# A change to a kernel

A Trainium2 kernel in Tile for eight cores. Each change is traced through the code before it is run; then its result is given, and at the end why.

## The inputs

From the reference program:

~~~python
D_MODEL = 1024
BATCH = 1
SEQ = 1024
DEPTH = 1
CHUNK = 64
HEAD_DIM = 64
N_HEADS_A = 8
N_HEADS_B = 8
WIDTH_A = N_HEADS_A * HEAD_DIM
WIDTH_B = N_HEADS_B * HEAD_DIM
LEFT_CHUNKS = 8
BAND = (LEFT_CHUNKS + 1) * CHUNK
REL_CLIP = 256
N_REL = 2 * REL_CLIP + 1
SB_BLOCK = 128
D_FF = -(-8 * D_MODEL // (3 * 256)) * 256
IN_COLS = 3 * WIDTH_A + 3 * WIDTH_B + 2 * D_MODEL
DEEPNORM_ALPHA = (2 * DEPTH) ** 0.25
DEEPNORM_BETA = (8 * DEPTH) ** -0.25
LN_EPS = 1e-5
kernel_name = "hybrid_chunk_relbias_stickbreaking_deepnorm"
_drawn_inputs = setup_float32
def setup_float32(seed: int = 0) -> dict:
    key = jax.random.key(0)
    ks = jax.random.split(key, 16)
    D = D_MODEL
    x = jax.random.normal(ks[0], (BATCH, SEQ, D), jnp.float32)
    w_in = jax.random.normal(ks[1], (DEPTH, D, IN_COLS), jnp.float32) * D ** -0.5
    col_scale = jnp.concatenate([
        jnp.ones((2 * WIDTH_A,)), jnp.full((WIDTH_A,), DEEPNORM_BETA),
        jnp.ones((2 * WIDTH_B,)), jnp.full((WIDTH_B,), DEEPNORM_BETA),
        jnp.ones((2 * D,))]).astype(jnp.float32)
    w_in = w_in * col_scale
    b_gate = 0.01 * jax.random.normal(ks[2], (DEPTH, 2 * D), jnp.float32)
    rel_bias = 0.1 * jax.random.normal(ks[3], (DEPTH, N_HEADS_A, N_REL), jnp.float32)
    w_proj_a = jax.random.normal(ks[4], (DEPTH, WIDTH_A, D), jnp.float32) * WIDTH_A ** -0.5
    w_proj_b = jax.random.normal(ks[5], (DEPTH, WIDTH_B, D), jnp.float32) * WIDTH_B ** -0.5
    w_out = jax.random.normal(ks[6], (DEPTH, D, D), jnp.float32) * (D ** -0.5 * DEEPNORM_BETA)
    ln1_g = 1.0 + 0.02 * jax.random.normal(ks[7], (DEPTH, D), jnp.float32)
    ln1_b = 0.02 * jax.random.normal(ks[8], (DEPTH, D), jnp.float32)
    w_ffn_in = jax.random.normal(ks[9], (DEPTH, D, 2 * D_FF), jnp.float32) * D ** -0.5
    w_ffn_out = jax.random.normal(ks[10], (DEPTH, D_FF, D), jnp.float32) * (D_FF ** -0.5 * DEEPNORM_BETA)
    ln2_g = 1.0 + 0.02 * jax.random.normal(ks[11], (DEPTH, D), jnp.float32)
    ln2_b = 0.02 * jax.random.normal(ks[12], (DEPTH, D), jnp.float32)
    return {"x": x, "w_in": w_in, "b_gate": b_gate, "rel_bias": rel_bias,
            "w_proj_a": w_proj_a, "w_proj_b": w_proj_b, "w_out": w_out,
            "ln1_g": ln1_g, "ln1_b": ln1_b, "w_ffn_in": w_ffn_in,
            "w_ffn_out": w_ffn_out, "ln2_g": ln2_g, "ln2_b": ln2_b}
def setup_float32(seed=0):
    import zlib
    import numpy as np
    out = dict(_drawn_inputs(seed))
    spreads = {}
    factors = {'b_gate': 64.0,
     'rel_bias': 8.0,
     'w_proj_a': 3.309,
     'ln1_g': 2.749,
     'ln1_b': 2.86,
     'ln2_g': 7.991,
     'ln2_b': 8.159}
    for name, (base, spread) in spreads.items():
        noise = np.random.default_rng([zlib.crc32(name.encode()), seed]).standard_normal(out[name].shape)
        drawn = base * np.exp(spread * noise) if base else spread * noise
        out[name] = __import__('jax').numpy.asarray(drawn.astype(out[name].dtype))
    for name, factor in factors.items():
        out[name] = (out[name] * factor).astype(out[name].dtype)
    return out
def setup_inputs():
    return {k: jnp.asarray(v).astype(jnp.bfloat16) for k, v in setup_float32(0).items()}
~~~

## The kernel

This version passes the check below.

~~~python
from concourse import mybir
import concourse.bass as bass
from concourse.libnrt import PhysicalAddress, get_dma_mask_from_physical, logical_to_physical_core_id
from concourse.kernels.custom_comms.operand import DstId, remote_transfer
NODE = 128
ALPHA = 2.0 ** 0.25
EPS = 1e-5
NEG = -1e30
DEPTH = 3
def input_shard_spec():
    return {"w_ffn_out": (None, "hbm", None)}
def plan(node):
    return [logical_to_physical_core_id(l, node, trn_type="TRN2") for l in range(NODE)]
def p2p(tc, cc, sem, sends_of, cap=16):
    for arm in tc.SwitchCoreId([mybir.EngineType.Pool], n=4 * NODE):
        phys = plan(arm.node_id_4 & 1)
        lg = arm.logical % NODE
        rank = lg % 8
        me = phys[lg]
        sends = sends_of(rank)
        taken = 0
        trs = []
        per = min(cap, 16 // max(1, len(sends)))
        for (d, s, o) in sends:
            pd = phys[lg - rank + d]
            free = get_dma_mask_from_physical(me, pd) & ~taken
            mine = [e for e in range(16) if free >> e & 1][:per]
            assert len(mine) == per, (hex(free), per)
            m = sum(1 << e for e in mine)
            taken |= m
            pa = PhysicalAddress.from_phys(pd)
            trs.append(remote_transfer(dst_ids=[DstId(rid=pa.rid, pnc=pa.pnc)], dma_engine_mask=m,
                                       remote_sem=sem.sem, src=s, dst=o))
        if trs:
            cc.remote_dma_fused(trs)
def kernel(tc, ins, outs):
    nc = tc.nc
    bf = mybir.dt.bfloat16
    f32 = mybir.dt.float32
    A = mybir.AluOpType
    F = mybir.ActivationFunctionType
    out = outs[0]
    G = [list(range(8))]
    x, w_in = ins["x"], ins["w_in"]
    pid = nc.partition_id()
    half = pid % 2
    import contextlib
    es = contextlib.ExitStack()
    with es:
        big = es.enter_context(tc.sbuf_pool(name="big", bufs=1))
        one = es.enter_context(tc.sbuf_pool(name="one", bufs=1))
        wk = es.enter_context(tc.sbuf_pool(name="wk", bufs=2))
        psp = es.enter_context(tc.psum_pool(name="psp", bufs=6))
        psb = es.enter_context(tc.psum_pool(name="psb", bufs=1))
        dram = es.enter_context(tc.tile_pool(name="dram", bufs=1, space=bass.MemoryType.DRAM))
        BT = dict(xs="b0", fi1="b0", xT="b1", fi2="b1", wg0="b2", fo0="b2", wg1="b3", fo1="b3", wp="b4", fin0="b4",
                  wo="b5", fin1="b5", fi0="b6")
        def btile(name):
            return big.tile([128, 8, 1024], bf, name=name, tag=BT[name])
        def ps(shape, dt=f32, name="ps"):
            t = psp.tile([128, 512 if dt == f32 else 1024], dt, name=name, tag="ps")
            if len(shape) == 2:
                return t[:, 0:shape[1]]
            return t[:, 0:shape[1] * shape[2]].rearrange("p (a b) -> p a b", a=shape[1])
        ident = one.tile([128, 128], bf, name="ident")
        nc.gpsimd.memset(ident[:], 1.0)
        nc.gpsimd.affine_select(out=ident[:], in_=ident[:], compare_op=A.is_equal, fill=0.0, base=0,
                                pattern=[[-1, 128]], channel_multiplier=1)
        tri = one.tile([128, 128], bf, name="tri")
        nc.gpsimd.memset(tri[:], -1.0)
        nc.gpsimd.affine_select(out=tri[:], in_=tri[:], compare_op=A.is_ge, fill=0.0, base=0,
                                pattern=[[-1, 128]], channel_multiplier=1)
        dmask = one.tile([128, 128], bf, name="dmask")
        nc.gpsimd.memset(dmask[:], NEG)
        nc.gpsimd.affine_select(out=dmask[:], in_=dmask[:], compare_op=A.is_ge, fill=0.0, base=0,
                                pattern=[[-1, 128]], channel_multiplier=1)
        nones = one.tile([128, 128], bf, name="nones")
        nc.gpsimd.memset(nones[:], -1.0)
        id64 = one.tile([128, 64], f32, name="id64")
        nc.vector.tensor_copy(id64[:], ident[:, 0:64])
        onesf = one.tile([128, 128], f32, name="onesf")
        nc.vector.memset(onesf[:], 1.0)
        avg = one.tile([128, 1], bf, name="avg")
        nc.vector.memset(avg[:], 1.0 / 1024)
        mhalf = one.tile([128, 1], f32, name="mhalf")
        nc.vector.memset(mhalf[:], -0.5)
        es.enter_context(tc.manual_schedule(engines={mybir.EngineType.PE, mybir.EngineType.Activation,
                                                     mybir.EngineType.DVE, mybir.EngineType.Pool}))
        hist = []
        def wdma(o, i):
            d = nc.sync.dma_start(out=o, in_=i)
            if len(hist) >= DEPTH:
                tc.add_manual_dep(d.ins, hist[-DEPTH].ins.name,
                                  mybir.DependencyInfo(mybir.DependencyClass.Sync, mybir.DependencyReason.DATA),
                                  reason="throttle")
            hist.append(d)
        warm = one.tile([128, 512], bf, name="warm", tag="h")
        nc.vector.memset(warm[:], 0.0)
        pwm = ps([128, 512], name="pwm")
        for _ in range(4):
            nc.tensor.matmul(pwm, warm[:, 0:128], warm[:], start=True, stop=True)
        xs = btile("xs")
        xT = btile("xT")
        nc.vector.memset(xT[:, :, 0:1], 0.0)
        rrow = one.tile([1, 768], bf, name="rrow", tag="snd")
        rtmp = one.tile([1, 513], bf, name="rtmp", tag="sp1_0")
        vec = one.tile([32, 128], bf, name="vec")
        wqkv = one.tile([128, 3, 8, 2, 64], bf, name="wqkv", tag="wqkv")
        hk = one.tile([128, 640], bf, name="hk")
        nc.scalar.dma_start(out=rtmp[:], in_=ins["rel_bias"][0, bass.ds(pid, 1), :])
        def ldx(b):
            nc.sync.dma_start(out=xs[:, b, :], in_=x[0, b * 128:(b + 1) * 128, :])
        def ldw(j):
            for ab in range(2):
                nc.sync.dma_start(out=wqkv[:, j, :, ab, :],
                                  in_=w_in[0, :, bass.ds(pid * 64 + (ab * 3 + j) * 512, 64)].rearrange("(k p) n -> p k n", p=128))
        ldx(0); ldx(1); ldw(0); ldx(2); ldx(3); ldw(1); ldx(4); ldx(5); ldw(2); ldx(6); ldx(7)
        qA = one.tile([128, 1024], bf, name="qA", tag="qA")
        qB = one.tile([128, 1024], bf, name="qB", tag="qB")
        kA = one.tile([128, 1024], bf, name="kA")
        kB = one.tile([128, 1024], bf, name="kB")
        RB = [one.tile([128, 512], bf, name=f"RB{i}") for i in range(7)]
        nc.vector.memset(qB[0:64, :], 0.0)
        nc.vector.memset(qA[64:128, :], 0.0)
        nc.vector.memset(kA[64:128, :], 0.0)
        nc.vector.memset(kB[0:64, :], -1.0)
        nc.vector.tensor_copy(rrow[:, 0:384], rtmp[:, 129:513])
        nc.vector.tensor_copy(rrow[:, 384:768], rtmp[:, 512:513].to_broadcast([1, 384]))
        src = rrow[:]
        nc.gpsimd.dma_start(out=vec[0:16, :], in_=ins["b_gate"][0, :].rearrange("(k p) -> k p", p=128))
        nc.gpsimd.dma_start(out=vec[16:24, :], in_=ins["ln1_g"][0, :].rearrange("(k p) -> k p", p=128))
        nc.gpsimd.dma_start(out=vec[24:32, :], in_=ins["ln1_b"][0, :].rearrange("(k p) -> k p", p=128))
        nc.gpsimd.dma_start(out=hk[:], in_=bass.AP(tensor=src.tensor, offset=src.offset, ap=[src.ap[0], [1, 128], [1, 640]]))
        nc.gpsimd.memset(hk[0:64, 0:64], NEG)
        nc.gpsimd.memset(hk[64:128, 576:640], NEG)
        wg = [btile("wg0"), btile("wg1")]
        for j in range(2):
            for k in range(8):
                wdma(wg[j][:, k:k + 1], w_in[0, k * 128:(k + 1) * 128, 3072 + j * 1024:4096 + j * 1024].rearrange("(k p) n -> p k n", p=128))
        wp = btile("wp")
        for j, n in enumerate(("w_proj_a", "w_proj_b")):
            for hh in range(0, 8, 2):
                wdma(wp[j * 64:(j + 1) * 64, hh:hh + 2], ins[n][0, hh * 64:hh * 64 + 128, :].rearrange("(h p) n -> p h n", p=64))
        wo = btile("wo")
        for k in range(8):
            wdma(wo[:, k:k + 1], ins["w_out"][0, k * 128:(k + 1) * 128, :].rearrange("(k p) n -> p k n", p=128))
        GRP = [4, 4, 3]
        fi = []
        fiT = []
        for gI in range(3):
            t = btile(f"fi{gI}")
            fiT.append(t)
            n = GRP[gI] * 128
            v = t[:].rearrange("p (t k) n -> p t (k n)", t=2).rearrange("p t (k n) -> p t k n", k=8)
            for tt in range(2):
                for k in range(0, 8, 2):
                    wdma(v[:, tt, k:k + 2, 0:n],
                         ins["w_ffn_in"][0, k * 128:k * 128 + 256, bass.ds(half * 1408 + (tt * 2816 + gI * 512), n)].rearrange("(k p) n -> p k n", p=128))
            fi.append(v)
        g2 = one.tile([128, 512], bf, name="g2")
        b2 = one.tile([128, 512], bf, name="b2")
        for t, n in ((g2, "ln2_g"), (b2, "ln2_b")):
            for j in range(2):
                wdma(t[j * 64:(j + 1) * 64, :], ins[n][0:1, j * 512:(j + 1) * 512].to_broadcast([64, 512]))
        fo = [btile("fo0"), btile("fo1")]
        def U_fo():
            mark = one.tile([1, 1], bf, name="mark")
            nc.gpsimd.tensor_copy(mark[:], wg[0][0:1, 0, 0:1])
            nc.gpsimd.tensor_copy(mark[:], wg[1][0:1, 0, 0:1])
            for k in range(11):
                wdma(fo[k // 8][:, k % 8:k % 8 + 1], ins["w_ffn_out"][0, k * 128:(k + 1) * 128, :].rearrange("(k p) n -> p k n", p=128))
        V = one.tile([128, 8, 128], bf, name="V")
        PIECES = [(0, 512), (512, 768), (768, 1024)]
        rcvs = {}
        dg = one.tile([128, 2, 64], f32, name="dg")
        nc.gpsimd.memset(dg[:], 0.0)
        x1s = [None, qA[:].rearrange("p (a k r) -> p a k r", a=2, k=8)]
        xrs = []
        for c in range(2):
            xr = one.tile([128, 8, 128], bf, name=f"xr{c}")
            nc.vector.memset(xr[:, :, 64:128], 0.0)
            xrs.append(xr)
        xo = one.tile([128, 8, 2, 64], bf, name="xo")
        ax = one.tile([128, 8, 2, 64], f32, name="ax")
        gt = one.tile([128, 16, 2, 64], bf, name="gt")
        vT = one.tile([128, 32], f32, name="vT")
        bgh = one.tile([128, 16], f32, name="bgh")
        g1x = one.tile([128, 8, 64], bf, name="g1x")
        b1x = one.tile([128, 8, 64], bf, name="b1x")
        def U_vec():
            pvec = ps([128, 32], bf, "pvec")
            nc.tensor.transpose(pvec[:], vec[:], ident[0:32, 0:32])
            nc.vector.tensor_copy(vT[:], pvec[:])
            nc.vector.tensor_scalar(bgh[:], vT[:, 0:16], 0.5, None, op0=A.mult)
            nc.gpsimd.tensor_copy(g1x[:], vT[:, 16:24].unsqueeze(2).to_broadcast([128, 8, 64]))
            nc.gpsimd.tensor_copy(b1x[:], vT[:, 24:32].unsqueeze(2).to_broadcast([128, 8, 64]))
        def U_x(b, act):
            pt = ps([128, 8, 128], bf, "xtp")
            for k in range(8):
                nc.tensor.transpose(pt[:, k, :], xs[:, b, k * 128:(k + 1) * 128], ident[:])
            if act is None:
                nc.vector.tensor_copy(xT[:, 0:5, b * 128:(b + 1) * 128], pt[:, 0:5])
                nc.scalar.copy(xT[:, 5:8, b * 128:(b + 1) * 128], pt[:, 5:8])
            else:
                (nc.scalar.copy if act else nc.vector.tensor_copy)(xT[:, :, b * 128:(b + 1) * 128], pt[:])
        pqs = {}
        def U_q(h, part=None):
            if part != 1:
                pqs[h] = ps([128, 512], name="pq")
            pq = pqs[h]
            w = slice(0, 512) if part is None else slice(part * 256, part * 256 + 256)
            for k in range(8):
                nc.tensor.matmul(pq[:, w], wqkv[:, 0, k].rearrange("p a n -> p (a n)"), xT[:, k, h * 512 + w.start:h * 512 + w.stop], start=k == 0, stop=k == 7)
            if part != 0:
                sl = slice(h * 512, (h + 1) * 512)
                nc.scalar.activation(qA[0:64, sl], pq[0:64], F.Copy, scale=0.125)
                nc.scalar.activation(qB[64:128, sl], pq[64:128], F.Copy, scale=0.125)
        def U_k(h):
            sl = slice(h * 512, (h + 1) * 512)
            pk = ps([128, 512], name="pk")
            for k in range(8):
                nc.tensor.matmul(pk[:], wqkv[:, 1, k].rearrange("p a n -> p (a n)"), xT[:, k, sl], start=k == 0, stop=k == 7)
            nc.vector.tensor_copy(kA[0:64, sl], pk[0:64])
            nc.scalar.copy(kB[64:128, sl], pk[64:128])
        pvs = {}
        def U_v(h, part, act):
            if part == 0:
                pvs[h] = ps([128, 4, 128], name="pv")
            pv = pvs[h]
            for b in range(part * 2, part * 2 + 2):
                for k in range(8):
                    r0 = (h * 4 + b) * 128
                    nc.tensor.matmul(pv[:, b, :], xT[:, k, r0:r0 + 128], wqkv[:, 2, k].rearrange("p a n -> p (a n)"), start=k == 0, stop=k == 7)
            if part == 1:
                (nc.scalar.copy if act else nc.vector.tensor_copy)(V[:, h * 4:(h + 1) * 4, :], pv[:])
        def U_own(c):
            nc.vector.tensor_copy(xo[:, :, c, :], xT[:, :, bass.ds(pid * 64 + c * 512, 64)])
            nc.vector.tensor_scalar(ax[:, :, c, :], xo[:, :, c, :], ALPHA, None, op0=A.mult)
        sp = {}
        def U_z(c, kb):
            q0, q1 = max(kb * 128, c * 512), c * 512 + 512
            pz = ps([128, 512], name="pz")[:, 0:q1 - q0]
            diag = kb * 128 >= c * 512
            nc.tensor.matmul(pz, kB[:, kb * 128:(kb + 1) * 128], qB[:, q0:q1], start=True, stop=not diag)
            if diag:
                nc.tensor.matmul(pz[:, 0:128], ident[:], dmask[:], start=False, stop=True)
            t = one.tile([128, q1 - q0], bf, name=f"sp{c}_{kb}", tag=f"sp{c}_{kb}")
            nc.scalar.activation(t[:], pz, F.Softplus)
            sp[c, kb] = t
        st_ = {}
        def U_As(b):
            k0 = max(0, b - 4)
            n = b + 1 - k0
            S = psb.tile([128, 1024], f32, name="S", tag="S")
            w0 = min(512, n * 128)
            nc.tensor.matmul(S[:, 0:w0], qA[:, b * 128:(b + 1) * 128], kA[:, k0 * 128:k0 * 128 + w0], start=True, stop=True)
            if n == 5:
                nc.tensor.matmul(S[:, 512:640], qA[:, b * 128:(b + 1) * 128], kA[:, k0 * 128 + 512:k0 * 128 + 640], start=True, stop=True)
            W = n * 128
            S2 = wk.tile([128, 640], f32, name="S2")
            mx = wk.tile([128, 1], f32, name="mx")
            nc.vector.tensor_tensor_reduce(S2[:, 0:W], S[:, 0:W], hk[:, 0:W][:, ::-1], 1.0, -3e38, A.add, A.max, mx[:])
            nmx = wk.tile([128, 1], f32, name="nmx")
            nc.vector.tensor_scalar(nmx[:], mx[:], -1.0, None, op0=A.mult)
            st_[b] = (k0, n, W, S2, nmx)
        def U_Ae(b):
            k0, n, W, S2, nmx = st_[b]
            P = wk.tile([128, 640], bf, name="P")
            sm = wk.tile([128, 1], f32, name="sm")
            nc.scalar.activation(P[:, 0:W], S2[:, 0:W], F.Exp, bias=nmx[:], accum_out=sm[:])
            st_[b] = (k0, n, W, P, sm)
        def U_An(b):
            k0, n, W, P, sm = st_[b]
            rs = wk.tile([128, 1], f32, name="rs")
            nc.vector.reciprocal(rs[:], sm[:])
            nc.vector.tensor_scalar(P[:, 0:W], P[:, 0:W], rs[:], None, op0=A.mult)
        def U_At(b):
            k0, n, W, P, sm = st_[b]
            pT = ps([128, 1024], bf, "pT")
            for j in range(n):
                nc.tensor.transpose(pT[:, j * 128:(j + 1) * 128], P[:, j * 128:(j + 1) * 128], ident[:])
            PT = wk.tile([128, 640], bf, name="PT")
            nc.vector.tensor_copy(PT[:, 0:W], pT[:, 0:W])
            st_[b] = (k0, n, PT)
        acc_ = {}
        OTs = {}
        def U_Ap(b):
            c = b // 4
            if b % 4 == 0:
                acc_["OA", c] = ps([128, 512], name="pOA")
                OTs[c] = wk.tile([128, 512], bf, name="OT")
            k0, n, PT = st_[b]
            o = (b % 4) * 128
            for j in range(n):
                nc.tensor.matmul(acc_["OA", c][:, o:o + 128], V[:, k0 + j, :], PT[:, j * 128:(j + 1) * 128], start=j == 0, stop=j == n - 1)
            if b % 4 == 3:
                nc.scalar.copy(OTs[c][0:64, :], acc_["OA", c][0:64])
        w_ = {}
        def U_B1(c, kb):
            top = 4 * c + 3
            q0, q1 = max(kb * 128, c * 512), c * 512 + 512
            diag = kb * 128 >= c * 512
            off = q0 - c * 512
            pw = ps([128, 512], name="pw")
            rhs = qB[:, q0:q1] if kb == top else acc_[c, kb][:, off:512]
            nc.tensor.matmul(pw[:, off:512], kB[:, kb * 128:(kb + 1) * 128], rhs, start=True, stop=False)
            if diag:
                nc.tensor.matmul(pw[:, off:off + 128], ident[:], dmask[:], start=False, stop=False)
            nc.tensor.matmul(pw[:, off:512], tri[:], sp[c, kb][:], start=False, stop=True)
            w = wk.tile([128, 512], bf, name="w")
            nc.scalar.activation(w[:, off:512], pw[:, off:512], F.Exp)
            w_[c, kb] = w
        def U_rb(c, ids):
            for i in ids:
                nc.vector.tensor_copy(RB[i][64:128, :], qB[64:128, c * 512:c * 512 + 512])
        sh = {}
        def U_sh(c, kb):
            s1 = sp[c, kb]
            t = wk.tile([64, 512], bf, name="sh")
            nc.gpsimd.tensor_copy(t[:, 0:s1.shape[1]], s1[64:128, :])
            sh[c, kb] = t
        def U_acc(c, kb):
            top = 4 * c + 3
            off = max(kb * 128, c * 512) - c * 512
            ao = max(0, (kb + 1) * 128 - c * 512)
            na = RB[(top - 1 - kb + 3 * c) % 7]
            s1 = sp[c, kb + 1]
            s2 = sh[c, kb + 1][:, 0:512 - ao]
            if kb == top - 1:
                nc.vector.tensor_tensor(na[0:64, ao:512], s2, s1[0:64, :], op=A.add)
            else:
                nc.vector.tensor_tensor(na[0:64, ao:512], acc_[c, kb + 1][0:64, ao:512], s1[0:64, :], op=A.add)
                nc.vector.tensor_tensor(na[0:64, ao:512], na[0:64, ao:512], s2, op=A.add)
            if ao > off:
                nc.gpsimd.memset(na[0:64, off:ao], 0.0)
            acc_[c, kb] = na
        def U_B2(c, kb):
            top = 4 * c + 3
            off = max(kb * 128, c * 512) - c * 512
            if kb == top:
                acc_["OB", c] = ps([128, 512], name="pOB")
            nc.tensor.matmul(acc_["OB", c][:, off:512], V[:, kb, :], w_[c, kb][:, off:512], start=kb == top, stop=kb == 0, skip_group_check=True)
        OTrs = {}
        def U_A2A(c):
            OT = OTs[c]
            (nc.scalar.copy if c else nc.vector.tensor_copy)(OT[64:128, :], acc_["OB", c][64:128])
            OTr = wk.tile([128, 8, 64], bf, name="OTr")
            with tc.collective(replica_groups=G, shared_outs=[OTr[:]], sems=1, stream=f"a{c}") as cc:
                (r,) = cc.sems
                n = cc.remote_dma_broadcast_einops(OTr[:], OT[:].rearrange("p (s f) -> p s f", s=8), remote_sem=r,
                                                   rearrange="R p S f -> S p R f")
                cc.wait_inc(r, n, acquire=[OTr[:]])
            OTrs[c] = OTr
        pgs = {}
        def U_g(m4):
            pg = ps([128, 4, 128], name="pg")
            for mm in range(4):
                m = m4 * 4 + mm
                for k in range(8):
                    nc.tensor.matmul(pg[:, mm, :], wg[m // 8][:, k, (m % 8) * 128:(m % 8 + 1) * 128],
                                     xo[:, k].rearrange("p c r -> p (c r)"), start=k == 0, stop=k == 7)
            pgs[m4] = pg
        def U_gt(m4):
            for mm in range(4):
                m = m4 * 4 + mm
                nc.scalar.activation(gt[:, m].rearrange("p c r -> p (c r)"), pgs[m4][:, mm, :], F.Tanh, bias=bgh[:, m:m + 1], scale=0.5)
        ms = {}
        def U_M1(c):
            OTr = OTrs[c]
            pa = ps([128, 8, 64], name="pa")
            pb = ps([128, 8, 64], name="pb")
            for m in range(8):
                for h in range(8):
                    nc.tensor.matmul(pa[:, m, :], wp[0:64, h, m * 128:(m + 1) * 128], OTr[0:64, h, :], start=h == 0, stop=h == 7)
                    nc.tensor.matmul(pb[:, m, :], wp[64:128, h, m * 128:(m + 1) * 128], OTr[64:128, h, :], start=h == 0, stop=h == 7)
            za = wk.tile([128, 8, 64], f32, name="za")
            zb = wk.tile([128, 8, 64], f32, name="zb")
            z = wk.tile([128, 8, 64], bf, name="z")
            nc.vector.scalar_tensor_tensor(za[:], gt[:, 0:8, c, :], 1.0, pa[:], op0=A.add, op1=A.mult)
            nc.vector.scalar_tensor_tensor(zb[:], gt[:, 8:16, c, :], 1.0, pb[:], op0=A.add, op1=A.mult)
            nc.vector.tensor_tensor(z[:], za[:], zb[:], op=A.add)
            ms[c] = z
        def U_M2(c):
            z = ms[c]
            pm = ps([128, 8, 64], name="pm")
            for m in range(8):
                for k in range(8):
                    nc.tensor.matmul(pm[:, m, :], wo[:, k, m * 128:(m + 1) * 128], z[:, k, :], start=k == 0, stop=k == 7)
            rr = wk.tile([128, 2, 8, 64], bf, name="rr", bufs=1)
            nc.vector.scalar_tensor_tensor(rr[:, 0], pm[:], 0.5, ax[:, :, c, :], op0=A.mult, op1=A.add)
            nc.vector.tensor_tensor(rr[:, 1], rr[:, 0], rr[:, 0], op=A.mult)
            ms[c] = rr
        def U_M3(c):
            rr = ms[c]
            pst = ps([128, 512], name="pst")
            for j in range(2):
                for k in range(8):
                    nc.tensor.matmul(pst[0:64, j:j + 1], rr[:, j, k, :], avg[:], start=k == 0, stop=k == 7)
            st = wk.tile([64, 4], f32, name="st")
            nc.vector.tensor_copy(st[:, 0:2], pst[0:64, 0:2])
            nc.vector.scalar_tensor_tensor(st[:, 2:3], st[:, 0:1], -1.0, st[:, 0:1], op0=A.mult, op1=A.mult)
            nc.vector.scalar_tensor_tensor(st[:, 3:4], st[:, 1:2], EPS, st[:, 2:3], op0=A.add, op1=A.add)
            rstd = wk.tile([64, 2], f32, name="rstd")
            nc.gpsimd.tensor_tensor(rstd[:, 0:1], st[:, 3:4], mhalf[0:64], op=A.pow)
            nc.vector.tensor_scalar(dg[0:64, 0, :], id64[0:64], rstd[:, 0:1], None, op0=A.mult)
            nc.vector.scalar_tensor_tensor(rstd[:, 1:2], st[:, 0:1], -1.0, rstd[:, 0:1], op0=A.mult, op1=A.mult)
            nc.vector.tensor_scalar(dg[0:64, 1, :], id64[0:64], rstd[:, 1:2], None, op0=A.mult)
        def U_M4(c):
            rr = ms[c]
            pbc = ps([128, 2, 64], name="pbc")
            nc.tensor.matmul(pbc, onesf[:], dg[:].rearrange("p a n -> p (a n)"), start=True, stop=True)
            d1 = wk.tile([128, 8, 64], f32, name="za")
            d2 = wk.tile([128, 8, 64], bf, name="z")
            d3 = wk.tile([128, 8, 64], bf, name="d3", bufs=1)
            if c == 0:
                x1s[0] = one.tile([128, 2, 8, 64], bf, name="x10", tag="wqkv")[:]
            x1 = x1s[c]
            nc.vector.tensor_tensor(d1[:], rr[:, 0], pbc[:, 0:1, :].to_broadcast([128, 8, 64]), op=A.mult)
            nc.vector.tensor_tensor(d2[:], d1[:], pbc[:, 1:2, :].to_broadcast([128, 8, 64]), op=A.add)
            nc.vector.tensor_tensor(d3[:], d2[:], g1x[:], op=A.mult)
            nc.vector.tensor_tensor(x1[:, 0], d3[:], b1x[:], op=A.add)
            with tc.collective(replica_groups=G, shared_outs=[x1[:, 1]], sems=1, stream=f"g{c}") as cc:
                (rsem,) = cc.sems
                p2p(tc, cc, rsem, lambda k: [(k ^ 1, x1[:, 0].rearrange("p k r -> p (k r)"), x1[:, 1].rearrange("p k r -> p (k r)"))])
                cc.wait_inc(rsem, 16, acquire=[x1[:, 1]])
            nc.gpsimd.tensor_copy(xrs[c][:, :, 0:64], x1[:, 0])
        hs = {}
        fs = {}
        def fmm(c, gI, tt, pp, sides=None):
            x1 = x1s[c]
            for mm in range(GRP[gI]):
                for k in range(8):
                    w = fi[gI][:, tt, k, mm * 128:(mm + 1) * 128]
                    if sides is None:
                        nc.tensor.matmul(pp[:, mm, :], w, x1[:, :, k, :], start=k == 0, stop=k == 7)
                    else:
                        nc.tensor.matmul(pp[:, mm, sides * 64:sides * 64 + 64], w, x1[:, sides, k, :], start=k == 0, stop=k == 7)
        def U_F0(c):
            h = hs[c] = one.tile([128, 11, 128], bf, name=f"h{c}", tag=["h", "wqkv"][c])
            pg = ps([128, 4, 128], name="fg")
            pu = ps([128, 4, 128], name="fu")
            for side in range(2):
                fmm(c, 0, 0, pg, side)
                fmm(c, 0, 1, pu, side)
            t = wk.tile([128, 4, 128], f32, name="za")
            nc.scalar.activation(t[:], pg, F.Tanh, scale=0.5)
            h1 = wk.tile([128, 4, 128], f32, name="zb")
            nc.vector.scalar_tensor_tensor(h1[:], t[:], 1.0, pg, op0=A.add, op1=A.mult)
            nc.vector.scalar_tensor_tensor(h[:, 0:4], h1[:], 0.5 / ALPHA, pu, op0=A.mult, op1=A.mult)
        def U_Fg(c, gI):
            x1 = x1s[c]
            if gI == 0:
                hs[c] = one.tile([128, 11, 128], bf, name=f"h{c}", tag=["h", "wqkv"][c])
            nb = GRP[gI]
            pg = ps([128, 4, 128], name="fg")
            fmm(c, gI, 0, pg)
            t = wk.tile([128, 4, 128], f32, name="za")
            nc.scalar.activation(t[:, 0:nb], pg[:, 0:nb], F.Tanh, scale=0.5)
            fs[c] = (pg, t)
        def U_Fu(c, gI):
            x1 = x1s[c]
            h = hs[c]
            nb = GRP[gI]
            pg, t = fs[c]
            pu = ps([128, 4, 128], name="fu")
            fmm(c, gI, 1, pu)
            h1 = wk.tile([128, 4, 128], f32, name="zb")
            nc.vector.scalar_tensor_tensor(h1[:, 0:nb], t[:, 0:nb], 1.0, pg[:, 0:nb], op0=A.add, op1=A.mult)
            nc.vector.scalar_tensor_tensor(h[:, gI * 4:gI * 4 + nb], h1[:, 0:nb], 0.5 / ALPHA, pu[:, 0:nb], op0=A.mult, op1=A.mult)
        def U_F(c, gI):
            U_Fg(c, gI)
            U_Fu(c, gI)
        fin_ = {}
        def U_O(c, q):
            c0, c1 = PIECES[q]
            h = hs[c]
            po = ps([128, 512], name="po")[:, 0:c1 - c0]
            for k in range(11):
                nc.tensor.matmul(po, h[:, k, :], fo[k // 8][:, k % 8, c0:c1], start=k == 0, stop=False, skip_group_check=True)
            for k in range(c0 // 128, c1 // 128):
                nc.tensor.matmul(po[:, k * 128 - c0:k * 128 - c0 + 128], xrs[c][:, k, :], ident[:], start=False, stop=True, skip_group_check=True)
            if q == 0:
                snd = one.tile([128, 1024], bf, name=f"snd{c}", tag="snd")
                v = wk.tile([64, 1024], f32, name="v", bufs=1)
                bs = wk.tile([64, 3, 6], f32, name="bs")
                fin_[c] = (snd, v, bs)
            snd, v, bs = fin_[c]
            sl = slice(c0, c1)
            nc.scalar.activation(snd[64:128, sl], po[64:128], F.Copy, scale=ALPHA)
            if (c, q) not in rcvs:
                for cc_ in range(2):
                    rcvs[cc_, q] = one.tile([64, c1 - c0], bf, name=f"rcv{cc_}{q}", tag=(f"sp1_{q + 1}", ("sp1_0", "sp1_4", "sp0_0")[q])[cc_])[:]
            rcv = rcvs[c, q]
            fin_[c, q] = po
            with tc.collective(replica_groups=G, shared_outs=[rcv], sems=1, stream=f"f{c}{q}") as cc:
                (rsem,) = cc.sems
                p2p(tc, cc, rsem, lambda k: [(k ^ 1, snd[64:128, sl], rcv)])
                cc.wait_inc(rsem, 16, acquire=[rcv])
        def U_Ov(c, q):
            snd, v, bs = fin_[c]
            sl = slice(*PIECES[q])
            nc.vector.scalar_tensor_tensor(v[:, sl], fin_[c, q][0:64], ALPHA, rcvs[c, q], op0=A.mult, op1=A.add)
            nc.vector.bn_stats(bs[:, q, :], v[:, sl])
        def U_La(c):
            snd, v, bs = fin_[c]
            mv = wk.tile([64, 3], f32, name="mv")
            rs = wk.tile([64, 2], f32, name="rs2")
            nc.vector.bn_aggr(mv[:, 0:2], bs[:])
            nc.vector.tensor_scalar(mv[:, 2:3], mv[:, 1:2], EPS, None, op0=A.add)
            nc.gpsimd.tensor_tensor(rs[:, 0:1], mv[:, 2:3], mhalf[0:64], op=A.pow)
            fin_[c] = (v, mv, rs)
        def U_Lb(c):
            v, mv, rs = fin_[c]
            nc.vector.scalar_tensor_tensor(rs[:, 1:2], mv[:, 0:1], -1.0, rs[:, 0:1], op0=A.mult, op1=A.mult)
            fin = [t[:].rearrange("p a b -> p (a b)")[:, 0:2048].rearrange("p (k n) -> p k n", k=8) for t in ((wp, wo), (fiT[0], fiT[1]))[c]]
            y = [wk.tile([128, 256], bf, name=f"y{j}", tag="P") for j in range(2)]
            y2 = [one.tile([128, 256], bf, name=f"y2{c}{j}", tag=f"y2{j}") for j in range(2)]
            for e in range(2):
                nc.vector.tensor_scalar(y[0][e * 64:e * 64 + 64, :], v[:, e * 512:e * 512 + 256], rs[:, 0:1], rs[:, 1:2], op0=A.mult, op1=A.add)
                nc.scalar.activation(y[1][e * 64:e * 64 + 64, :], v[:, e * 512 + 256:e * 512 + 512], F.Identity, scale=rs[:, 0:1], bias=rs[:, 1:2])
            for j in range(2):
                nc.vector.tensor_tensor(y2[j][:], y[j][:], g2[:, j * 256:j * 256 + 256], op=A.mult)
                nc.vector.tensor_tensor(y2[j][:], y2[j][:], b2[:, j * 256:j * 256 + 256], op=A.add)
            with tc.collective(replica_groups=G, shared_outs=fin, sems=2, stream=f"o{c}") as cc:
                for j in range(2):
                    p2p(tc, cc, cc.sems[j], lambda k: [(0, y2[j][:], fin[j][:, k, :])], cap=8)
                for j in range(2):
                    for arm in tc.SwitchCoreId([mybir.EngineType.Pool], n=4 * NODE):
                        if arm.logical % 8 == 0:
                            cc.wait_inc(cc.sems[j], 64, acquire=[fin[j]])
            for j in range(2):
                for e, eng in enumerate((nc.sync, nc.scalar if c else nc.sync)):
                    eng.dma_start(out=out[0, c * 512:c * 512 + 512, e * 512 + j * 256:e * 512 + j * 256 + 256].rearrange("(r p) n -> p r n", p=64),
                                  in_=fin[j][e * 64:(e + 1) * 64])
        U_x(0, False); U_x(1, None); U_x(2, False); U_q(0, 0); U_x(3, None)
        U_q(0, 1); U_k(0)
        U_x(4, False); U_x(5, False); U_As(0); U_Ae(0); U_v(0, 0, True)
        U_An(0); U_As(1); U_Ae(1); U_x(6, False); U_At(0); U_x(7, None)
        U_An(1); U_As(2); U_v(0, 1, True); U_Ae(2); U_At(1); U_rb(0, range(3))
        U_An(2); U_As(3); U_Ae(3); U_q(1); U_At(2); U_Ap(0); U_Ap(1); U_An(3); U_own(0); U_own(1)
        U_k(1); U_At(3); U_Ap(2)
        U_z(0, 3); U_z(0, 2); U_z(0, 1); U_Ap(3); U_z(0, 0)
        for kb in (3, 2, 1):
            U_sh(0, kb); U_acc(0, kb - 1)
        U_v(1, 0, False); U_z(1, 7); U_z(1, 6); U_z(1, 5); U_v(1, 1, False); U_z(1, 4); U_z(1, 3)
        U_As(4); U_z(1, 2); U_z(1, 1); U_z(1, 0); U_vec(); U_g(0)
        U_rb(1, (3, 4, 5, 6))
        for kb in (7, 6, 5, 4):
            U_sh(1, kb); U_acc(1, kb - 1)
        U_B1(0, 3); U_B1(0, 2); U_g(1); U_B2(0, 3); U_B1(0, 1); U_B2(0, 2); U_B1(0, 0); U_B2(0, 1)
        U_Ae(4); U_As(5); U_gt(0); U_B2(0, 0); U_A2A(0)
        U_An(4); U_Ae(5); U_gt(1); U_g(2); U_At(4); U_rb(1, (0, 1, 2))
        U_An(5); U_As(6); U_B1(1, 7); U_Ae(6); U_gt(2); U_Ap(4); U_g(3); U_At(5); U_B2(1, 7)
        U_An(6); U_As(7); U_B1(1, 6); U_Ae(7); U_Ap(5); U_B1(1, 5); U_gt(3); U_B2(1, 6); U_At(6)
        U_sh(1, 3); U_acc(1, 2); U_B1(1, 4); U_B2(1, 5); U_An(7); U_sh(1, 2); U_acc(1, 1); U_M1(0)
        U_Ap(6); U_B1(1, 3); U_B2(1, 4); U_At(7); U_sh(1, 1); U_acc(1, 0)
        U_M2(0)
        U_B1(1, 2); U_B2(1, 3)
        U_M3(0)
        U_Ap(7); U_B1(1, 1); U_B2(1, 2)
        U_M4(0)
        U_B1(1, 0); U_B2(1, 1); U_B2(1, 0); U_A2A(1); U_fo()
        U_F0(0)
        U_M1(1)
        U_F(0, 1)
        U_M2(1)
        U_Fg(0, 2); U_M3(1); U_Fu(0, 2); U_M4(1)
        for q in range(3):
            U_O(0, q)
        U_Fg(1, 0); U_Ov(0, 0); U_Ov(0, 1); U_Ov(0, 2); U_La(0); U_Fu(1, 0); U_Lb(0); U_F(1, 1); U_F(1, 2)
        for q in range(3):
            U_O(1, q)
            U_Ov(1, q)
        U_La(1); U_Lb(1)
~~~

## The check

Each version is built for the chip and then run in the instruction-level simulator with its race detector on. The run must end, and the outputs must be finite and agree with the reference within bounds. A version can fail by a data race, a semaphore race, a deadlock, NaN or inf, wrong values, a read of memory that it has not written, or a refusal by the build. The simulator fills memory that was never written with NaN and refuses most reads of bytes that still belong to an earlier tile. Tile gives a tile its slot at its first write; tiles of one tag take their slots in the order in which the code first writes them, while other ready work may be reordered; a deadlock over slots is found when the kernel is built.

## Change 1, to the kernel above

~~~diff
--- before.py
+++ after.py
@@ -54,7 +54,7 @@
         psb = es.enter_context(tc.psum_pool(name="psb", bufs=1))
         dram = es.enter_context(tc.tile_pool(name="dram", bufs=1, space=bass.MemoryType.DRAM))
         BT = dict(xs="b0", fi1="b0", xT="b1", fi2="b1", wg0="b2", fo0="b2", wg1="b3", fo1="b3", wp="b4", fin0="b4",
-                  wo="b5", fin1="b5", fi0="b6")
+                  wo="b5", fin1="b5", xT1="b6", fi0="b6")
         def btile(name):
             return big.tile([128, 8, 1024], bf, name=name, tag=BT[name])
         def ps(shape, dt=f32, name="ps"):
@@ -102,6 +102,9 @@
         xs = btile("xs")
         xT = btile("xT")
         nc.vector.memset(xT[:, :, 0:1], 0.0)
+        xT1 = btile("xT1")[:].rearrange("p a b -> p (a b)")[:, 0:4096].rearrange("p (k R r) -> p k R r", k=8, R=8)
+        xT1v = xT1.rearrange("p k R r -> p k (R r)")
+        nc.vector.memset(xT1[:, 0, 0, 0:1], 0.0)
         rrow = one.tile([1, 768], bf, name="rrow", tag="snd")
         rtmp = one.tile([1, 513], bf, name="rtmp", tag="sp1_0")
         vec = one.tile([32, 128], bf, name="vec")
@@ -114,7 +117,10 @@
             for ab in range(2):
                 nc.sync.dma_start(out=wqkv[:, j, :, ab, :],
                                   in_=w_in[0, :, bass.ds(pid * 64 + (ab * 3 + j) * 512, 64)].rearrange("(k p) n -> p k n", p=128))
-        ldx(0); ldx(1); ldw(0); ldx(2); ldx(3); ldw(1); ldx(4); ldx(5); ldw(2); ldx(6); ldx(7)
+        ldx(0); ldx(1); ldw(0); ldx(2); ldx(3); ldw(1)
+        for c in range(2):
+            nc.sync.dma_start(out=xs[c * 64:(c + 1) * 64, 4, :], in_=x[0, bass.ds(pid * 64 + c * 512, 64), :])
+        ldw(2)
         qA = one.tile([128, 1024], bf, name="qA", tag="qA")
         qB = one.tile([128, 1024], bf, name="qB", tag="qB")
         kA = one.tile([128, 1024], bf, name="kA")
@@ -180,7 +186,7 @@
             xr = one.tile([128, 8, 128], bf, name=f"xr{c}")
             nc.vector.memset(xr[:, :, 64:128], 0.0)
             xrs.append(xr)
-        xo = one.tile([128, 8, 2, 64], bf, name="xo")
+        xo = one.tile([128, 2, 8, 64], bf, name="xo")
         ax = one.tile([128, 8, 2, 64], f32, name="ax")
         gt = one.tile([128, 16, 2, 64], bf, name="gt")
         vT = one.tile([128, 32], f32, name="vT")
@@ -210,7 +216,7 @@
             pq = pqs[h]
             w = slice(0, 512) if part is None else slice(part * 256, part * 256 + 256)
             for k in range(8):
-                nc.tensor.matmul(pq[:, w], wqkv[:, 0, k].rearrange("p a n -> p (a n)"), xT[:, k, h * 512 + w.start:h * 512 + w.stop], start=k == 0, stop=k == 7)
+                nc.tensor.matmul(pq[:, w], wqkv[:, 0, k].rearrange("p a n -> p (a n)"), xT[:, k, w] if h == 0 else xT1v[:, k, w], start=k == 0, stop=k == 7)
             if part != 0:
                 sl = slice(h * 512, (h + 1) * 512)
                 nc.scalar.activation(qA[0:64, sl], pq[0:64], F.Copy, scale=0.125)
@@ -219,7 +225,7 @@
             sl = slice(h * 512, (h + 1) * 512)
             pk = ps([128, 512], name="pk")
             for k in range(8):
-                nc.tensor.matmul(pk[:], wqkv[:, 1, k].rearrange("p a n -> p (a n)"), xT[:, k, sl], start=k == 0, stop=k == 7)
+                nc.tensor.matmul(pk[:], wqkv[:, 1, k].rearrange("p a n -> p (a n)"), xT[:, k, sl] if h == 0 else xT1v[:, k, :], start=k == 0, stop=k == 7)
             nc.vector.tensor_copy(kA[0:64, sl], pk[0:64])
             nc.scalar.copy(kB[64:128, sl], pk[64:128])
         pvs = {}
@@ -229,13 +235,21 @@
             pv = pvs[h]
             for b in range(part * 2, part * 2 + 2):
                 for k in range(8):
-                    r0 = (h * 4 + b) * 128
-                    nc.tensor.matmul(pv[:, b, :], xT[:, k, r0:r0 + 128], wqkv[:, 2, k].rearrange("p a n -> p (a n)"), start=k == 0, stop=k == 7)
+                    nc.tensor.matmul(pv[:, b, :], xT[:, k, b * 128:b * 128 + 128] if h == 0 else xT1v[:, k, b * 128:b * 128 + 128], wqkv[:, 2, k].rearrange("p a n -> p (a n)"), start=k == 0, stop=k == 7)
             if part == 1:
                 (nc.scalar.copy if act else nc.vector.tensor_copy)(V[:, h * 4:(h + 1) * 4, :], pv[:])
         def U_own(c):
-            nc.vector.tensor_copy(xo[:, :, c, :], xT[:, :, bass.ds(pid * 64 + c * 512, 64)])
-            nc.vector.tensor_scalar(ax[:, :, c, :], xo[:, :, c, :], ALPHA, None, op0=A.mult)
+            nc.vector.tensor_scalar(ax[:, :, c, :], xo[:, c], ALPHA, None, op0=A.mult)
+        def U_xo():
+            pt = ps([128, 8, 128], bf, "xtp")
+            for k in range(8):
+                nc.tensor.transpose(pt[:, k, :], xs[:, 4, k * 128:(k + 1) * 128], ident[:])
+            nc.vector.tensor_copy(xo[:, 1], pt[:, :, 64:128])
+            nc.scalar.copy(xo[:, 0], pt[:, :, 0:64])
+            with tc.collective(replica_groups=G, shared_outs=[xT1], sems=1, stream="xg") as cc:
+                (r,) = cc.sems
+                n = cc.remote_dma_broadcast_einops(xT1, xo[:, 1], remote_sem=r, repeat="R p k r -> S p k R r")
+                cc.wait_inc(r, n, acquire=[xT1])
         sp = {}
         def U_z(c, kb):
             q0, q1 = max(kb * 128, c * 512), c * 512 + 512
@@ -358,7 +372,7 @@
                 m = m4 * 4 + mm
                 for k in range(8):
                     nc.tensor.matmul(pg[:, mm, :], wg[m // 8][:, k, (m % 8) * 128:(m % 8 + 1) * 128],
-                                     xo[:, k].rearrange("p c r -> p (c r)"), start=k == 0, stop=k == 7)
+                                     xo[:, :, k, :], start=k == 0, stop=k == 7)
             pgs[m4] = pg
         def U_gt(m4):
             for mm in range(4):
@@ -534,12 +548,11 @@
                                   in_=fin[j][e * 64:(e + 1) * 64])
         U_x(0, False); U_x(1, None); U_x(2, False); U_q(0, 0); U_x(3, None)
         U_q(0, 1); U_k(0)
-        U_x(4, False); U_x(5, False); U_As(0); U_Ae(0); U_v(0, 0, True)
-        U_An(0); U_As(1); U_Ae(1); U_x(6, False); U_At(0); U_x(7, None)
+        U_As(0); U_Ae(0); U_v(0, 0, True); U_xo()
+        U_An(0); U_As(1); U_Ae(1); U_z(0, 3); U_z(0, 2); U_At(0)
         U_An(1); U_As(2); U_v(0, 1, True); U_Ae(2); U_At(1); U_rb(0, range(3))
-        U_An(2); U_As(3); U_Ae(3); U_q(1); U_At(2); U_Ap(0); U_Ap(1); U_An(3); U_own(0); U_own(1)
-        U_k(1); U_At(3); U_Ap(2)
-        U_z(0, 3); U_z(0, 2); U_z(0, 1); U_Ap(3); U_z(0, 0)
+        U_An(2); U_As(3); U_z(0, 1); U_z(0, 0); U_Ae(3); U_At(2); U_Ap(0); U_Ap(1); U_q(1); U_An(3); U_own(0); U_own(1)
+        U_At(3); U_Ap(2); U_k(1); U_Ap(3)
         for kb in (3, 2, 1):
             U_sh(0, kb); U_acc(0, kb - 1)
         U_v(1, 0, False); U_z(1, 7); U_z(1, 6); U_z(1, 5); U_v(1, 1, False); U_z(1, 4); U_z(1, 3)
~~~

### Trace

1. The diff, hunk by hunk.
 - `BT`: `xT1` joins tag `b6`, ahead of `fi0`.
 - `xT1` tile: the first 4096 elements viewed as `p k R r`, a merged view `xT1v`, a one-column DVE memset.
 - Loads: `ldx(4..7)` go; two 64-row loads fill `xs[:, 4]`.
 - `xo` becomes `[128, 2, 8, 64]`.
 - `U_q`, `U_k`, `U_v`: h=1 reads `xT1v`.
 - `U_own` keeps only the `ax` product; `U_xo` adds 8 transposes, two copies and collective `xg`.
 - `U_g`: rhs is `xo[:, :, k, :]`.
 - Schedule: `U_x(4..7)` removed, `U_xo` added, the `U_z(0, *)` calls moved earlier, `U_q(1)` and `U_k(1)` later.

2. Tag `b6`. Could `fi0` take the slot before `xT1`? The `fi0` loads are written well before the `U_xo` calls, but `nc.vector.memset(xT1[:, 0, 0, 0:1], 0.0)` stands before them and is the first write. So `xT1` holds the slot first and `fi0` waits for its last reader, `U_v(1, 1)`. SP order is wg, wp, wo, then `fi0`, `fi1`, `fi2`, g2, b2. `U_v(1, 1)` needs xs, wqkv and the collective. The xs and wqkv loads precede the `wdma` calls on SP, and the collective runs on Pool. The throttle links a `wdma` only to the third one before it. No load needed by `U_v(1, 1)` sits behind `fi0`, so no cycle forms.

3. Loads. For c=0, partitions 0..63 of `xs[:, 4]` receive rows pid*64..pid*64+63; for c=1, partitions 64..127 receive rows 512+pid*64 onward. All 128 partitions are written. Slots 5..7 of xs are no longer written; does anything still read them? The calls left are `U_x(0)` to `U_x(3)` and `U_xo`, which reads index 4. Nothing reads 5..7.

4. `U_xo`. Eight transposes of `xs[:, 4, k*128:...]` fill `pt` `[128, 8, 128]` bf16, 2 KiB, one bank. Column j of block k is row j of the tile, so 0..63 are the c=0 rows and 64..127 the c=1 rows. `xo[:, 1]` takes 64:128 and `xo[:, 0]` takes 0:64, both `[128, 8, 64]`. DVE and ScalarE read one bank, which the Trainium skill's PSUM page calls a collision if simultaneous. Tile orders two engines on one bank of one tensor, so the reads are serial. Both are PSUM-to-SBUF copies on engines able to read PSUM.

5. Broadcast layout. Source rank R sends `[p, k, r]` to `[p, k, R, r]` of every rank S. Column R*64+r of `xT1v` then holds row 512+R*64+r. For R=0, r=0 it is row 512; R=3, r=10 gives 714; R=7, r=63 gives 1023. That is what `xT[:, k, 512 + col]` held. Strides k=512, R=64, r=1 make the (R r) merge legal, and all 8*8*64=4096 elements are covered, so the unwritten upper half of the slot is never read. The builder's code for `repeat=` is not printed; the pattern names each axis consistently, and the printed `rearrange=` call has the same form.

6. Ordering of remote writes. Can a peer write `xT1` before this core's memset, or before its slot exists? `xT1` is in `shared_outs`, the declaration under which ready signals go to peers, and the memset is an earlier tracked access. The receiver runs `cc.wait_inc(r, n, acquire=[xT1])` before PE reads it. Every rank's part must be counted to reach n, so no write remains outstanding when `fi0` later overwrites the slot. Source `xo[:, 1]` is never rewritten after the copy, so a late source read is harmless. In `U_xo` this broadcast is the only transfer that names the semaphore `r`.

7. Pool neighbours. Before `xg`: constant memsets, vec and hk DMAs, hk memsets, the `dg` memset. After it: `U_sh(0, 3)`. Could Pool's wait starve what produces the data? The data come from PE, DVE and ScalarE up to `U_xo`. DVE needs hk for `U_As(0)`, and those Pool instructions precede the wait. All ranks issue their send before waiting for the arrivals, so no core-to-core cycle appears through that wait.

8. Indices in `U_q`, `U_k`, `U_v`. `U_q(0, 0)`: w=0:256, xT blocks 0 and 1, written. `U_q(0, 1)`: 256:512, after `U_x(3)`. `U_q(1)`: w=0:512 of `xT1v`. `U_v(1, 1)`: b=2 and 3, columns 256:512. All in bounds, and xT columns 512..1023 now have no readers.

9. `U_own` and `U_g`. `ax[:, :, c, :]` and `xo[:, c]` are both `[128, 8, 64]`. In `U_g`, `xo[:, :, k, :]` is `[128, 2, 64]`, 128 columns in c, r order, matching `gt`'s c, r. `fmm` feeds the same shape against a 128-column output. `U_own` follows `U_xo`.

10. Moved `U_z(0, *)`. They read kB and qB columns 0..511, complete after `U_k(0)` and both halves of `U_q(0)`; the filler halves are memset earlier. `sp0_*` tags get their first tiles here; the rcv reuse comes much later.

11. PSUM slots, six for tag ps. After `U_v(0, 0)`: pv stays open, then xtp, pz, pz, pT(0), five live at most; `U_v(0, 1)` closes pv before `U_At(1)`. Later pz, pz, pT(2), pOA, pq, with pT(3) sixth; the pz tiles are freed by Softplus, which ScalarE runs before `U_Ae(3)`. `U_Ae(3)` needs `U_As(3)`, earlier on PE and DVE. pk follows pT(3) and needs one freed slot, given by pz. No cycle.

12. The wk rings. PT has 2 slots: `U_At(2)`'s copy waits for `U_Ap(0)`, which on PE follows only the `U_At(2)` transposes; `U_At(3)` waits for `U_Ap(1)`, already issued. P for `U_Ae(3)` waits for `U_At(1)`, earlier on PE. `U_As(4)` and `U_z(1, 7)` come after `U_k(1)`. These close.

13. Weighing. The riskiest access is the peers' write into `xT1`, in a slot later used by `fi0`. It is closed by the early memset, `shared_outs`, and `cc.wait_inc(r, n, acquire=[xT1])` ahead of the h=1 matmuls. The remaining doubt is the unprinted `repeat=` path. A pass is forecast.

Verdict before the run: it passes the check (chance of passing: 83 in 100).

### Result

The version passed the check.

## Why change 1 passed

A near version deadlocked:

~~~text
concourse.bass_interp.DeadlockException: Deadlock detected!
Tile xT1_149 (needed by I-387, InstRemoteDMABroadcastHostgenTriggerAnt from kernel.py::248) is waiting for a slot of tag 'b6' of pool 'big' (bufs=1); all of that tag's slots are held by fi0_227.
Tile fo0_260 (needed by I-1775, InstDMACopy from kernel.py::91) is waiting for a slot of tag 'b2' of pool 'big' (bufs=1); all of that tag's slots are held by wg0_191.
If the tiles on a line above must be live at the same time, raise bufs= for their tag or give some of them another tag.
[cut]
~~~

From that version to this one:

~~~diff
--- before.py
+++ after.py
@@ -105,4 +105,5 @@
         xT1 = btile("xT1")[:].rearrange("p a b -> p (a b)")[:, 0:4096].rearrange("p (k R r) -> p k R r", k=8, R=8)
         xT1v = xT1.rearrange("p k R r -> p k (R r)")
+        nc.vector.memset(xT1[:, 0, 0, 0:1], 0.0)
         rrow = one.tile([1, 768], bf, name="rrow", tag="snd")
         rtmp = one.tile([1, 513], bf, name="rtmp", tag="sp1_0")
~~~

The riskiest place is tag `b6`, which `xT1` and `fi0` share in pool `big` with bufs=1. The rule comes from the check's text: a tile takes its slot at its first write, and tiles of one tag are first written in code order.

`nc.vector.memset(xT1[:, 0, 0, 0:1], 0.0)` stands before the `wdma` loads of `fi0`, so `xT1` holds the slot first. `fi0` then waits until the last h=1 reader, `U_v(1, 1)`, is done. No input of that reader sits behind `fi0`.

The near version lacks only that memset. There the first write of `xT1` comes with the opening of the collective in `U_xo`, written after the `fi0` loads. Its message says so: `xT1_149`, needed by I-387, a remote DMA broadcast, waits while `fi0_227` holds `b6`. `fi0` is read first by `U_F0(0)`, behind the h=1 work on TensorE that needs `xT1`; that closes the loop. The line about `fo0_260` and `wg0_191` likely follows, since the `U_g` reads of `wg0`, which must end before it is freed, come after the stuck h=1 work.

The broadcast covers all 8·8·64 = 4096 elements of the view in each partition. It is a push of 2 per sender, 16 in all, and `acquire=[xT1]` makes this core's later reads of `xT1` wait for that count.

On a chip. No chip run of this version is shown, and a pass in the simulator leaves that open.

The trace in hindsight. Step 2 decided it: it asked whether `fi0` could take the slot first and closed on the memset, the line that the near version lacks.

Step 6 is false in "The receiver runs `cc.wait_inc(r, n, acquire=[xT1])`": the call executes nothing by default, and this core's later accesses to `xT1` wait for the count.

Step 7 is false in "Could Pool's wait starve" and "those Pool instructions precede the wait": at `cc.wait_inc` Pool holds no wait for this count. Its conclusion of no cycle stands.

Step 6's account of ready signals rested on unprinted builder code, as did the `repeat=` doubt in steps 5 and 13. The pass settles the latter for this call in the simulator.

To carry over. When a new tile shares a one-slot tag with a tile that is loaded early but read late, check which of the two is written first in code order, and that the earlier one's last reader needs nothing from the later one.
